# A change to a kernel

A Trainium2 kernel in raw Bass. Each change is traced through the code before it is run; then its result is given, and at the end why.

## The inputs

From the reference program:

~~~python
D_MODEL = 1024
BATCH = 1
SEQ = 512
DEPTH = 2
CHUNK = 64
HEAD_DIM = 64
A_HEADS = 8
A_LEFT_CHUNKS = 8
A_BAND = (A_LEFT_CHUNKS + 1) * CHUNK
REL_CLIP = 128
A_WIDTH = A_HEADS * HEAD_DIM
B_HEADS = 8
B_KV_HEADS = 2
B_WINDOW = 128
B_LEFT_CHUNKS = B_WINDOW // CHUNK - 1
B_BAND = (B_LEFT_CHUNKS + 1) * CHUNK
B_WIDTH = B_HEADS * HEAD_DIM
B_KV_WIDTH = B_KV_HEADS * HEAD_DIM
N_BRANCHES = 2
IN_COLS = 3 * A_WIDTH + B_WIDTH + 2 * B_KV_WIDTH + N_BRANCHES * D_MODEL
D_FF = 2816
N_EXPERTS = 8
TOP_K = 2
D_FF_EXPERT = 1408
N_DENSE = (DEPTH + 1) // 2
N_MOE = DEPTH // 2
EPS = 1e-6
NEG_INF = -1e30
kernel_name = "hybrid_chunk_relpos_swa_sink_moe"
_drawn_inputs = setup_inputs
def setup_inputs(seed: int = 0) -> dict:
    key = jax.random.key(seed)
    ks = jax.random.split(key, 20)
    def nrm(k, shape, scale):
        return jax.random.normal(k, shape, jnp.float32) * scale
    return {
        "x": nrm(ks[0], (BATCH, SEQ, D_MODEL), 1.0),
        "norm_mix": 1.0 + nrm(ks[1], (DEPTH, D_MODEL), 0.05),
        "w_in": nrm(ks[2], (DEPTH, D_MODEL, IN_COLS), D_MODEL ** -0.5),
        "b_gate": nrm(ks[3], (DEPTH, N_BRANCHES * D_MODEL), 0.1),
        "rel_bias": nrm(ks[4], (DEPTH, A_HEADS, 2 * REL_CLIP + 1), 0.1),
        "sinks": nrm(ks[5], (DEPTH, B_HEADS), 0.5),
        "w_branch_a": nrm(ks[6], (DEPTH, A_WIDTH, D_MODEL), A_WIDTH ** -0.5),
        "w_branch_b": nrm(ks[7], (DEPTH, B_WIDTH, D_MODEL), B_WIDTH ** -0.5),
        "w_out": nrm(ks[8], (DEPTH, D_MODEL, D_MODEL), D_MODEL ** -0.5),
        "norm_ffn": 1.0 + nrm(ks[9], (DEPTH, D_MODEL), 0.05),
        "ffn_w_gate": nrm(ks[10], (N_DENSE, D_MODEL, D_FF), D_MODEL ** -0.5),
        "ffn_w_up": nrm(ks[11], (N_DENSE, D_MODEL, D_FF), D_MODEL ** -0.5),
        "ffn_w_down": nrm(ks[12], (N_DENSE, D_FF, D_MODEL), D_FF ** -0.5),
        "w_router": nrm(ks[13], (N_MOE, D_MODEL, N_EXPERTS), D_MODEL ** -0.5),
        "moe_w_gate": nrm(ks[14], (N_MOE, N_EXPERTS, D_MODEL, D_FF_EXPERT), D_MODEL ** -0.5),
        "moe_w_up": nrm(ks[15], (N_MOE, N_EXPERTS, D_MODEL, D_FF_EXPERT), D_MODEL ** -0.5),
        "moe_w_down": nrm(ks[16], (N_MOE, N_EXPERTS, D_FF_EXPERT, D_MODEL), D_FF_EXPERT ** -0.5),
        "norm_final": 1.0 + nrm(ks[17], (D_MODEL,), 0.05),
    }
def setup_inputs(seed=0):
    import zlib
    import numpy as np
    out = dict(_drawn_inputs(seed))
    spreads = {}
    factors = {'b_gate': 3.989, 'rel_bias': 2.921, 'sinks': 3.804}
    for name, (base, spread) in spreads.items():
        noise = np.random.default_rng([zlib.crc32(name.encode()), seed]).standard_normal(out[name].shape)
        drawn = base * np.exp(spread * noise) if base else spread * noise
        out[name] = __import__('jax').numpy.asarray(drawn.astype(out[name].dtype))
    for name, factor in factors.items():
        out[name] = (out[name] * factor).astype(out[name].dtype)
    return out
~~~

## The kernel

This version passes the check below. Parts that the changes do not touch are left out, as marked.

~~~python
from contextlib import ExitStack
import concourse.bass as bass
from concourse import mybir
F32 = mybir.dt.float32
F32R = mybir.dt.float32r
BF16 = mybir.dt.bfloat16
U32 = mybir.dt.uint32
I32 = mybir.dt.int32
ALU = mybir.AluOpType
ACT = mybir.ActivationFunctionType
AX = mybir.AxisListType
P = 128
D = 1024
T = 512
DEPTH = 2
KD = D // P
TT = T // P
# ... lines 18 to 44 left out
EXPERTS = 8
# ... lines 46 to 52 left out
SLOTS = 2
TAIL = P // 2
CAP = P + TAIL
ROUNDS = -(-T // CAP)
LISTS = ROUNDS * EXPERTS * SLOTS
PAD_H, PAD_Y = T, 2 * T
LOOP_SLOT = 16
def build_kernel(nc, xT, g_mix, w_in, b_gate, rel_ext, sinks, w_a, w_b, w_out, g_ffn, w_gu, w_down, w_router,
                 moe_gu, moe_down, g_ffn_row, g_final_row, out):
    ctx = ExitStack()
    with ctx:
        def sb(name, shape, dt=F32, where=ctx):
            return where.enter_context(nc.sbuf_tensor(name, shape, dt))
        def sem(name):
            return ctx.enter_context(nc.semaphore(name))
# ... lines 68 to 75 left out
        rinv = sb("rinv", [P, 2 * DEPTH, TT])
# ... lines 77 to 87 left out
        gates = sb("gates", [P, N_GATE, T], F32, gated_place)
        gated_place.close()
        merged_place = ExitStack()
        merged = sb("merged", [P, N_GATE, T], F32R, merged_place)
        merged_place.close()
        k_hi = sb("k_hi", [P, HEADS, T], F32R, attn)
        k_lo = sb("k_lo", [P, HEADS, T], F32R, attn)
        kb_hi = sb("kb_hi", [P, 2, T], F32R, attn)
        kb_lo = sb("kb_lo", [P, 2, T], F32R, attn)
        q_both = sb("q_both", [P, 2 * HEADS, T], F32R, attn)
        v_both = sb("v_both", [P, TT, 2 * N_V, P], F32R, attn)
        probs = sb("probs", [P, 2, T], F32, attn)
        pT_hi = sb("pT_hi", [P, PT_BLOCKS, P], F32R, attn)
        pT_lo = sb("pT_lo", [P, PT_BLOCKS, P], F32R, attn)
        bias = norm[:, 0:2 * P]
        bias_t = sb("bias_t", [P, 2, T + 1], F32, attn)
        y_other = sb("y_other", [P, T], F32, attn)
        y_sum = sb("y_sum", [P, T], F32, attn)
        alibi = sb("alibi", [P, 2 * P], F32, attn)
        far = sb("far", [P, DEPTH, HEADS], F32, attn)
        sink = sb("sink", [P, DEPTH, HEADS], F32, attn)
        nfar = sb("nfar", [P, DEPTH, HEADS], F32, attn)
        bg = sb("bg", [P, DEPTH, N_GATE], F32, attn)
        stat = sb("stat", [P, 6, 4], F32, attn)
        attn.close()
        ffn = ExitStack()
        a_hi = sb("a_hi", [P, KF, T], F32R, ffn)
        a_lo = sb("a_lo", [P, KF, T], F32R, ffn)
        silu = sb("silu", [P, 2, T], F32, ffn)
        act = sb("act", [P, 2, T], F32, ffn)
        ffn.close()
        routed = ExitStack()
        x_rows = sb("x_rows", [P, TT, D], F32, routed)
        h_rows = sb("h_rows", [P, TT, D], F32, routed)
        m_raw = sb("m_raw", [P, M_EARLY, UNIT], F32, routed)
        m_hi = sb("m_hi", [P, M_SPL - 1, UNIT], F32R, routed)
        m_lo = sb("m_lo", [P, M_SPL - 1, UNIT], F32R, routed)
        gf_row = sb("gf_row", [P, D], F32, routed)
        rt = sb("rt", [P, 14, TT, EXPERTS], F32, routed)
        r1 = sb("r1", [P, 12, TT], F32, routed)
# ... lines 128 to 134 stand in the diff
        in_column = sb("in_column", [P, 2 * TT, LISTS], F32, routed)
        row_hit = sb("row_hit", [P, 2 * TT, P], F32R, routed)
        entry_hit = sb("entry_hit", [P, 2 * TT, LISTS, 2], F32R, routed)
        lists = sb("lists", [P, LISTS, 2], U32, routed)
        last_row = sb("last_row", [P, SLOTS, TT], F32, routed)
        last_gate = sb("last_gate", [P, TT], F32, routed)
        tile_base = sb("tile_base", [P, TT], F32, routed)
        counts = sb("counts", [P, EXPERTS], I32, routed)
        most = sb("most", [P, 1], I32, routed)
        routed.close()
        dense.close()
        expert = ExitStack()
        m_raw_last = sb("m_raw_last", [P, UNIT], F32, expert)
        m_hi_last = sb("m_hi_last", [P, UNIT], F32R, expert)
        m_lo_last = sb("m_lo_last", [P, UNIT], F32R, expert)
        y_last_lo = sb("y_last_lo", [P, D], F32R, expert)
        xg = sb("xg", [P, SLOTS, D], F32, expert)
        xt_hi = sb("xt_hi", [P, KD, P], F32R, expert)
        xt_lo = sb("xt_lo", [P, KD, P], F32R, expert)
        xt_both = sb("xt_both", [P, KD, P], F32R, expert)
        m_silu = sb("m_silu", [P, SLOTS, T], F32, expert)
        m_act = sb("m_act", [P, SLOTS, T], F32, expert)
        at_hi = sb("at_hi", [P, KFE, P], F32R, expert)
        at_lo = sb("at_lo", [P, KFE, P], F32R, expert)
        at_both = sb("at_both", [P, KFE, P], F32R, expert)
        m_other = sb("m_other", [TAIL, 2, T], F32, expert)
        y_stage = sb("y_stage", [P, SLOTS, D], F32, expert)
        expert.close()
        logits_T = y_stage[0:2 * EXPERTS, 0, 0:T]
        flat = lambda tile: tile[:].rearrange("p f c -> p (f c)")[:, 0:D]
        last_parts = ((flat(at_hi), flat(at_lo)), (flat(at_both), y_last_lo[:]))
        last_hit = row_hit[:].rearrange("p (s t) c -> p s t c", s=SLOTS)
        def raw_of(u):
            b = u % M_RAW
            return m_raw[:, b, :] if b < M_EARLY else h_rows[:, b - M_EARLY, :] if b < M_EARLY + TT else m_raw_last[:]
        def hi_of(u):
            return m_hi[:, u % M_SPL, :] if u % M_SPL < M_SPL - 1 else m_hi_last[:]
        def lo_part(u):
            return m_lo[:, u % M_SPL, :] if u % M_SPL < M_SPL - 1 else m_lo_last[:]
        def y_of(t, c):
            return raw_of(2 * M_RAW + 2 * t + c)
# ... lines 176 to 186 left out
        gains_in, small_in = sem("gains_in"), sem("small_in")
        x_in = [sem(f"x_in{k}") for k in range(KD)]
        basics, consts = sem("basics"), sem("consts")
        const_step = sem("const_step")
        drained_act, drained_dve = sem("drained_act"), sem("drained_dve")
        x_updated, squared, summed = sem("x_updated"), sem("squared"), sem("summed")
        mean_ready, norm_root, rinv_ready = (sem(n) for n in ("mean_ready", "norm_root", "rinv_ready"))
        rms_ready, h_hi_ready, h_lo_ready = sem("rms_ready"), sem("h_hi_ready"), sem("h_lo_ready")
        kq_scaled, kq_hi_ready = sem("kq_scaled"), sem("kq_hi_ready")
        gate_scaled, ffn_scaled, up_scaled = sem("gate_scaled"), sem("ffn_scaled"), sem("up_scaled")
        vT_scaled, vT_turned, v_hi_ready, v_lo_ready = sem("vT_scaled"), sem("vT_turned"), sem("v_hi_ready"), sem("v_lo_ready")
        bias_in, bias_masked, bias_ready = sem("bias_in"), sem("bias_masked"), sem("bias_ready")
        k_doubled = sem("k_doubled")
        scores_ready, nmax_ready = sem("scores_ready"), sem("nmax_ready")
        exp_ready, rcp_ready, probs_ready, sink_column = sem("exp_ready"), sem("rcp_ready"), sem("probs_ready"), sem("sink_column")
        pT_ready, pT_hi_ready, pT_lo_ready, pv_done = sem("pT_ready"), sem("pT_hi_ready"), sem("pT_lo_ready"), sem("pv_done")
        y_moved, y_added, y_hi_ready, y_lo_ready = sem("y_moved"), sem("y_added"), sem("y_hi_ready"), sem("y_lo_ready")
        gated, merged32, merged_hi, merged_lo = sem("gated"), sem("merged32"), sem("merged_hi"), sem("merged_lo")
        silu_ready, act_ready, a_hi_ready, a_lo_ready = sem("silu_ready"), sem("act_ready"), sem("a_hi_ready"), sem("a_lo_ready")
        out_sent = sem("out_sent")
        m_full = [sem(f"m_full{i}") for i in range(M_RAW)]
        m_hi_ready, m_lo_ready, m_done = sem("m_hi_ready"), sem("m_lo_ready"), sem("m_done")
        rows_turned, rows_copied = sem("rows_turned"), sem("rows_copied")
        h32_ready = sem("h32_ready")
        logits_ready, logits_turned = sem("logits_ready"), sem("logits_turned")
        gap_ready, gap_exp = sem("gap_ready"), sem("gap_exp")
        route_consts, route_step, picks_ready, ranks_ready = sem("route_consts"), sem("route_step"), sem("picks_ready"), sem("ranks_ready")
        places_ready, lists_summed, lists_ready, counts_ready = sem("places_ready"), sem("lists_summed"), sem("lists_ready"), sem("counts_ready")
        pool_step = sem("pool_step")
        rows_in = sem("rows_in")
        zero_row_sent, h_row_sent = sem("zero_row_sent"), sem("h_row_sent")
        xg_in = [sem("xg_in0"), sem("xg_in1")]
        xt_turned, xt_hi_ready, xt_lo_ready = sem("xt_turned"), sem("xt_hi_ready"), sem("xt_lo_ready")
        m_silu_ready, m_act_ready = sem("m_silu_ready"), sem("m_act_ready")
        at_turned, at_hi_ready, at_lo_ready = sem("at_turned"), sem("at_hi_ready"), sem("at_lo_ready")
        y_copied = sem("y_copied")
        tail_clear, tail_moved, tail_summed, tail_up = sem("tail_clear"), sem("tail_moved"), sem("tail_summed"), sem("tail_up")
        y_sent = [sem("y_sent0"), sem("y_sent1")]
        stage_free = sem("stage_free")
        moe_done = sem("moe_done")
# ... lines 227 to 232 stand in the diff
        N_SMALL = 5
        def expert_units():
            for c, nb in enumerate(CHUNKS):
                for what in ("gate", "up"):
                    for j in range(4):
                        yield what, c, j, 2 * nb * P
            for f in range(KFE - 1):
                yield "down", 0, f, D
            for half in range(2):
                yield "down", half * T, KFE - 1, T
        UNITS = list(expert_units())
        assert len(UNITS) == M_UNITS and M_UNITS % M_RAW == 0 and M_UNITS % M_SPL == 0 and M_UNITS == 3 * M_RAW
        CHUNK_END = {c: {w: max(u for u, x in enumerate(UNITS) if x[0] == w and x[1] == c) for w in ("gate", "up")}
                     for c in range(len(CHUNKS))}
        Y_BANKS = (6, 2)
        DOWN0 = M_UNITS - N_DOWN_E
        def down_turns(j, slots):
            if j < KFE - 1:
                turns = [(0, j, (0, 1)), (1, j - 1, (0, 1))]
            elif j == KFE - 1:
                turns = [(0, KFE - 1, (0,))]
            else:
                turns = [(0, KFE - 1, (1,)), (1, KFE - 2, (0, 1)), (1, KFE - 1, (0, 1))]
            return [(sl, f, part) for sl, f, part in turns if sl < slots and f >= 0]
        def down_unit(f, half):
            return (DOWN0 + f, half * T) if f < KFE - 1 else (DOWN0 + f + half, 0)
        SOON = SLOTS * EXPERTS
        def h32(k):
            if k < 2:
                return gf_row[:, k * T:(k + 1) * T]
            n = MIX_START[DEPTH - 1] + U_OUT + 5 + (k - 2) // 2
            return raw[:, n % RAW, k % 2 * T:(k % 2 + 1) * T]
        H32_AT = ((0,), (1,), (), (), (2,), (3,), (4, 5, 6), (7,))
        def router_parts():
            of = w_hi[:, U_ROUTER % SPL, :].rearrange("p (k c) -> p k c", c=P)
            return of[:, :, 0:EXPERTS], of[:, :, EXPERTS:2 * EXPERTS]
        router_raw = raw[:, U_ROUTER % RAW, :].rearrange("p (k c) -> p k c", c=P)[:, :, 0:EXPERTS]
        FIRST_LOADS = ((0, 1), (2, 3), (4,), (5,), (6,))
        TURN_LATER = 2
        TURN_LAST, TURN_X = DOWN0 + 2, (DOWN0 + 4, DOWN0 + 7)
        TURNED_AT = {CHUNK_END[0]["up"] + 1 + TURN_LATER: 0, CHUNK_END[1]["up"] + 1 + TURN_LATER: 1, TURN_LAST: 2}
        N_SEC = EXPERTS
# ... lines 275 to 280 left out
        MORE_SEC = (ROUNDS - 1) * EXPERTS
# ... lines 282 to 285 left out
        def parts_of(hi, lo, both, sl, c0, c1):
            if sl == 0:
                return hi[:, c0:c1, :], lo[:, c0:c1, :]
            return both[:, c0:c1, 0:TAIL], both[:, c0:c1, TAIL:P]
        def used_columns(of, sl):
            return of if sl == 0 else of[:, :, 0:TAIL]
# ... lines 292 to 343 left out
        def _(sp):
# ... lines 345 to 348 left out
            def expert_unit(e, u):
                what, c, j, cols = UNITS[u % M_UNITS]
                src = moe_down if what == "down" else moe_gu[c]
                row = j if what == "down" else 4 * (what == "up") + j
                c0 = c if what == "down" else 0
                sp.dma_start(raw_of(u)[:, 0:cols], src[bass.ds(e, 1), row, :, c0:c0 + cols].rearrange("e p c -> p (e c)")
# ... lines 355 to 371 left out
            for layer in range(DEPTH):
# ... lines 373 to 381 left out
                for j, (which, i) in enumerate(BRANCHES):
# ... lines 383 to 390 left out
                if layer == 0:
                    for u in range(N_GU):
                        load(FFN_START + u, w_gu[u])
                        if u % 2 and u // 2 < 2 * ZERO_PIECES:
                            q = u // 2
                            sp.dma_start((y_dram, y_more)[q % 2].rearrange("(q p) d -> q p d", p=P)[q // 2].rearrange("p (r c) -> p r c", c=2 * P),
                                         bias_t[:, 0:1, 0:2 * P].to_broadcast([P, D // (2 * P), 2 * P])).then_inc(zero_sent, 16)
# ... lines 398 to 401 left out
            def weights(first, sections):
                with sp.Fori(0, sections) as i:
                    own, following = i % EXPERTS, (i + 1) % EXPERTS
# ... lines 405 to 428 left out
            def send_out():
                for j, (t, c0, c1) in enumerate(OUT_PIECES):
# ... lines 431 to 436 left out
            with sp.If(sp.value_load(most[0:1, 0:1], min_val=0, max_val=T) > CAP):
# ... lines 438 to 453 left out
        def _(pool):
# ... lines 455 to 481 left out
            def gate_lo(layer, g, half):
# ... lines 483 to 488 left out
                ins = pool.tensor_tensor(lo, raw[:, n % RAW, c0:c1], hi.bitcast(F32), ALU.subtract)
# ... lines 490 to 504 left out
            def distance_tile(layer, hh):
# ... lines 506 to 510 left out
                pool.tensor_scalar(bias_t[:, H % 2, 2 * P:T], alibi[:], -2.0 ** -(head + 1), None, ALU.mult)
# ... lines 512 to 520 left out
            def head_lo(layer, hh):
# ... lines 522 to 524 left out
                pool.tensor_tensor(y_lo[r:r + HD, :], y_sum[r:r + HD, :], y_hi[r:r + HD, :].bitcast(F32),
                                   ALU.subtract).then_inc(y_lo_ready, 1)
# ... lines 527 to 532 left out
                bias_mask(layer * HEADS + 1)
                for hh in range(-2, 2 * HEADS - 1):
                    if hh >= -1:
                        after_step(layer, 4 * hh + 8)
                        gate_lo(layer, hh + 1, 0)
                        after_step(layer, 4 * hh + 9)
                        gate_lo(layer, hh + 1, 1)
                    if hh + 4 < HEADS:
                        bias_rows(layer * HEADS + hh + 4)
                    if hh >= 0:
                        after_step(layer, 4 * hh + 10)
                        head_hi(layer, hh)
                    if hh + 4 < HEADS:
                        bias_mask(layer * HEADS + hh + 4)
                    elif hh + 4 < 2 * HEADS:
                        distance_tile(layer, hh + 4)
                    if hh >= 0:
                        after_step(layer, 4 * hh + 11)
                        head_lo(layer, hh)
            steps = [0]
            def one(ins):
                steps[0] += 1
                ins.then_inc(pool_step, 1)
                pool.wait_ge(pool_step, steps[0])
            pool.wait_ge(bias_masked, DEPTH * HEADS)
            pool.wait_ge(x_updated, 3 * KD)
            one(pool.memset(all_ones[:], 1.0))
            one(pool.memset(before[:], 1.0))
            one(pool.affine_select(out=before[:], in_=before[:], compare_op=ALU.is_gt, fill=0.0, base=0,
                                   pattern=[[1, P]], channel_multiplier=-1))
            one(pool.iota(rt[:, 0, :, :], [[0, TT], [-1, EXPERTS]], base=EXPERTS, channel_multiplier=0,
                          allow_small_or_imprecise_dtypes=True))
            one(pool.iota(rt[:, 1, :, :], [[0, TT], [SLOTS, EXPERTS]], base=0, channel_multiplier=0,
                          allow_small_or_imprecise_dtypes=True))
            for c in range(2):
                mine = slice(c * TT, (c + 1) * TT)
                one(pool.iota(entry[:, mine, 0], [[P, TT]], base=-PAD_H, channel_multiplier=1, allow_small_or_imprecise_dtypes=True))
                one(pool.iota(entry[:, mine, 1], [[2 * P, TT]], base=c - PAD_Y, channel_multiplier=2, allow_small_or_imprecise_dtypes=True))
            one(pool.iota(numbers[:], [[1, P]], base=0, channel_multiplier=0, allow_small_or_imprecise_dtypes=True))
            one(pool.iota(tile_base[:], [[-P, TT]], base=PAD_H, channel_multiplier=0, allow_small_or_imprecise_dtypes=True))
# ... lines 573 to 578 stand in the diff
            pool.wait_ge(h_row_sent, 16 * TT)
            pool.wait_ge(lists_ready, 1)
            def where_used(p, sl, second_round, move):
                rows = (P, TAIL)[sl]
                if second_round or (p < N_SEC and sl == 0):
                    move(rows)
                    return
                used = (counts[0:1, p:p + 1], P) if p < N_SEC else (most[0:1, 0:1], CAP)
                with pool.If(pool.value_load(used[0], min_val=0, max_val=T) > used[1]):
                    move(rows)
                with pool.Else():
                    move(2)
            def gather(p, second_round=False):
                for sl in range(SLOTS):
                    def rows_in_slot(n):
                        pool.indirect_dma_start(
                            out=xg[0:n, sl, :], out_offset=None, in_=h_dram,
                            in_offset=bass.IndirectOffsetOnAxis(ap=lists[0:n, SLOTS * p + sl, 0:1], axis=0)).then_inc(xg_in[sl], 16)
                    if p == 0:
                        rows_in_slot(P)
                    else:
                        where_used(p, sl, second_round, rows_in_slot)
            def sent_by(p):
                return 16 * (p if p <= LAST else p - 1)
            def next_rows(p, second_round):
                for sl in range(SLOTS):
                    pool.wait_ge(xg_in[sl], 16 * (p + 2))
                pool.wait_ge(xt_turned, 4 * (p + 2))
                gather(min(p + 2, N_SEC + MORE_SEC - 1), second_round=second_round)
            def moves(first, sections, to):
                for p in range(first, first + sections):
                    next_rows(p, first > 0)
                    for sl in range(SLOTS):
                        if p:
                            pool.wait_ge(y_sent[sl], sent_by(p))
                        pool.sem_inc(stage_free, 1)
                    for sl in range(SLOTS):
                        pool.wait_ge(y_copied, SLOTS * p + SLOTS + sl + 1)
                        where_used(p, sl, first > 0, lambda n: pool.indirect_dma_start(
                            out=to, out_offset=bass.IndirectOffsetOnAxis(ap=lists[0:n, SLOTS * p + sl, 1:2], axis=0),
# ... lines 619 to 634 left out
            def first_rows():
                pool.wait_ge(mixed, 1)
                pool.tensor_tensor(first_out, x_rows[:, 0, :], gf_row[:], ALU.mult).then_inc(scaled, 1)
            with pool.If(pool.value_load(most[0:1, 0:1], min_val=0, max_val=T) > CAP):
# ... lines 639 to 648 left out
        def _(act_):
# ... lines 650 to 676 left out
            def rows_copy(q):
# ... lines 678 to 680 left out
                if q < TT:
                    A.activation(h_rows[:, t, :], rows, ACT.Copy, scale=rinv[:, 3, t:t + 1]).then_inc(rows_copied, 1)
# ... lines 683 to 712 left out
            for layer in range(DEPTH):
# ... lines 714 to 790 left out
                for j, (which, i) in enumerate(BRANCHES):
# ... lines 792 to 854 left out
            A.activation(logits_T, ps[0:2 * EXPERTS, LOGIT_BANK, :], ACT.Copy).then_inc(logits_ready, 1)
# ... lines 856 to 859 left out
            A.wait_ge(gap_ready, 1)
            A.activation(r1[:, 3, :], r1[:, 2, :], ACT.Exp).then_inc(gap_exp, 1)
# ... lines 862 to 871 left out
            def section(i, first, slots, last=False):
# ... lines 873 to 879 left out
                for u in range(M_UNITS):
# ... lines 881 to 884 left out
                    for c in range(len(CHUNKS)):
                        if u == CHUNK_END[c]["up"] and slots > 1:
                            A.wait_ge(m_act_ready, i * 6 + (6 * first + 2 * c + 2))
                            moved(1, ps[TAIL:P, 3, 0:CHUNKS[c] * P])
# ... lines 889 to 891 left out
                    for c in range(len(CHUNKS)):
                        w = CHUNKS[c] * P
                        if u == CHUNK_END[c]["gate"]:
                            if slots > 1:
                                if c == 0:
                                    A.wait_ge(y_copied, i * SLOTS + (SLOTS * first + SLOTS))
                                moved(0, ps[TAIL:P, 1, 0:w])
                            A.wait_ge(m_act_ready, i * 6 + (6 * first + 2 * c + 1))
                            A.activation(m_silu[:, 0, 0:w], ps[:, 0, 0:w], ACT.Silu).then_inc(m_silu_ready, SLOTS // slots)
                            if slots > 1:
                                A.wait_ge(tail_summed, i * len(CHUNKS) + (len(CHUNKS) * first + c + 1))
                                A.activation(m_silu[0:TAIL, 1, 0:w], m_silu[0:TAIL, 1, 0:w], ACT.Silu).then_inc(m_silu_ready, 1)
# ... lines 904 to 920 left out
                if slots > 1:
                    A.activation(m_other[:].rearrange("p b c -> p (b c)"),
                                 ps[TAIL:P, Y_BANKS[1]:Y_BANKS[1] + 2, :].rearrange("p b c -> p (b c)"),
# ... lines 924 to 926 left out
            def norm_rows():
                warm_root()
                A.wait_ge(stage_free, SLOTS * N_SEC)
                for t in range(TT):
                    A.wait_ge(mixed, t + 1)
                    A.activation(y_stage[:, t % 2, :], x_rows[:, t, :], ACT.Square, accum_out=r1[:, 8, t:t + 1]).then_inc(sq_ready, 1)
                    A.wait_ge(sq_ready, t + 1)
                    A.activation(r1[:, 9, t:t + 1], r1[:, 8, t:t + 1], ACT.Sqrt, scale=1.0 / D, bias=eps[:, 0:1]).then_inc(root_ready, 1)
                    if t == 1:
                        A.wait_ge(scaled, 1)
                        A.wait_ge(inv_ready, 1)
                        A.activation(first_out, first_out, ACT.Copy, scale=r1[:, 6, 0:1]).then_inc(act_out, 1)
# ... lines 939 to 945 left out
            with A.If(crowded > CAP):
# ... lines 947 to 965 left out
        def _(V):
            def split_lo(n, cols=UNIT):
                V.wait_ge(hi_ready, n + 1)
                hi, lo = split_of(n, 0, cols)
                V.tensor_tensor(lo, raw[:, n % RAW, 0:cols], hi.bitcast(F32), ALU.subtract).then_inc(lo_ready, 1)
            def expert_lo(done, u):
                cols = UNITS[u % M_UNITS][3]
                V.wait_ge(m_hi_ready, done + (u + 1))
                V.tensor_tensor(lo_part(u)[:, 0:cols], raw_of(u)[:, 0:cols], hi_of(u)[:, 0:cols].bitcast(F32),
                                ALU.subtract).then_inc(m_lo_ready, 1)
            def lo_of(out, full, hi):
                return V.tensor_tensor(out, full, hi.bitcast(F32), ALU.subtract)
            def sum_squares(i, k):
# ... lines 979 to 983 left out
                else:
                    V.wait_ge(summed, i)
                    V.tensor_tensor(norm[:], norm[:], ps[:, SQ_BANK + i % 2, :], ALU.add).then_inc(summed, 1)
            def h_split_lo(i):
                j, k = i // KD, i % KD
                V.wait_ge(h_hi_ready, i + 1)
                V.scalar_tensor_tensor(out=h_lo[:, k, :], in0=xs[:, k, :], scalar=gains[:, gain_of(j), k:k + 1],
                                       in1=h_hi[:, k, :].bitcast(F32), op0=ALU.mult, op1=ALU.subtract).then_inc(h_lo_ready, 1)
            def rms(j):
# ... lines 993 to 995 left out
                else:
                    V.reciprocal(rinv[:, j, :], root_[:]).then_inc(rinv_ready, 1)
            def scaled(out, bank):
                return V.tensor_tensor(out, ps[:, bank, :], rms_inv[:], ALU.mult)
            def small_consts():
                V.wait_ge(small_in, 16 * N_SMALL)
                V.tensor_scalar(bg[:], bg[:], 0.5, None, ALU.mult)
                V.tensor_scalar(nfar[:], far[:], -1.0, None, ALU.mult).then_inc(consts, 1)
                V.wait_ge(consts, 2)
                V.scalar_tensor_tensor(out=alibi[:], in0=alibi[:], scalar=-1.0, in1=alibi[:], op0=ALU.mult,
# ... lines 1006 to 1018 left out
            for layer in range(DEPTH):
# ... lines 1020 to 1028 left out
                for u in range(N_PROJ):
# ... lines 1030 to 1043 left out
                    for g, (own, hi, lo, other) in enumerate(halves(u)):
                        to = hi[other, :] if lo is None else lo[own, :]
                        low = V.scalar_tensor_tensor(out=to, in0=ps[own, unit_bank(u), :], scalar=SCALE if 4 <= u < 12 else 1.0,
                                                     in1=hi[own, :].bitcast(F32), op0=ALU.mult, op1=ALU.subtract)
# ... lines 1048 to 1065 left out
                for tick in range(STEPS + 6):
                    if tick < STEPS:
# ... lines 1068 to 1073 left out
                        if st["a"]:
                            V.tensor_tensor_reduce(out=sc[:, 0:nk], in0=sc[:, 0:nk], in1=bias_t[:, H % 2, T - nk:T], scale=-1.0,
                                                   scalar=-MASKED, op0=ALU.add, op1=ALU.min,
                                                   accum_out=stat[:, 1, c:c + 1]).then_inc(nmax_ready, 1)
                        else:
# ... lines 1079 to 1082 left out
                            V.tensor_tensor_reduce(out=probs[:, s % 2, 0:nk + 1], in0=sc[:, 2 * P - nk:2 * P + 1],
                                                   in1=bias_t[:, H % 2, T - nk:T + 1], scale=-1.0, scalar=-MASKED,
                                                   op0=ALU.add, op1=ALU.min, accum_out=stat[:, 1, c:c + 1]).then_inc(nmax_ready, 1)
                    if tick == 1:
                        v_lo(N_V - 1)
                    if 1 <= tick < STEPS + 1:
# ... lines 1089 to 1093 left out
                        V.tensor_scalar(t[:, 0:nk], t[:, 0:nk], stat[:, 5, c:c + 1], None, ALU.mult).then_inc(probs_ready, 1)
# ... lines 1095 to 1108 left out
                    if tick >= 9 and tick % 4 == 1:
# ... lines 1110 to 1116 left out
                        V.tensor_tensor(y_sum[r:r + HD, :], ps[r:r + HD, O_BANK + hh % 2, :], y_other[r:r + HD, :],
                                        ALU.add).then_inc(y_added, 1)
# ... lines 1119 to 1125 left out
                def gated_sum(i, mm):
# ... lines 1127 to 1130 left out
                    V.scalar_tensor_tensor(out=term(mm, 1), in0=gates[:, 2 * (2 * i + mm) + 1, :], scalar=1.0,
                                           in1=ps[:, zb + mm, :], op0=ALU.add, op1=ALU.mult)
                    V.scalar_tensor_tensor(out=term(mm, 0), in0=gates[:, 2 * (2 * i + mm), :], scalar=1.0,
                                           in1=ps[:, za + mm, :], op0=ALU.add, op1=ALU.mult).then_inc(gated, 1)
                def merge(i, mm):
                    m = layer * KD + 2 * i + mm
                    V.wait_ge(gated, m + 1)
                    V.tensor_tensor(term(mm, 0), term(mm, 0), term(mm, 1), ALU.add).then_inc(merged32, 1)
                def merge_lo(i, mm):
                    m = layer * KD + 2 * i + mm
                    V.wait_ge(merged_hi, m + 1)
                    V.scalar_tensor_tensor(out=merged[:, 2 * (2 * i + mm) + 1, :], in0=term(mm, 0), scalar=0.5,
                                           in1=merged[:, 2 * (2 * i + mm), :].bitcast(F32), op0=ALU.mult,
                                           op1=ALU.subtract).then_inc(merged_lo, 1)
                for j, (which, i) in enumerate(BRANCHES):
# ... lines 1146 to 1168 left out
                for u in range(N_OUT):
                    n = n0 + U_OUT + u
                    if layer == DEPTH - 1 and n + 2 == last:
                        V.wait_ge(hi_ready, last + 1)
                        V.tensor_tensor(router_parts()[1], router_raw, router_parts()[0].bitcast(F32), ALU.subtract).then_inc(lo_ready, 1)
# ... lines 1174 to 1176 left out
                    V.tensor_tensor(xs[:, u, :], xs[:, u, :], ps[:, T_BANK + n % 2, :], ALU.add).then_inc(x_updated, 1)
# ... lines 1178 to 1186 left out
                if layer == 0:
                    split_lo(FFN_START + 2)
                    V.wait_ge(rms_ready, norm_i + 2)
                    for u in range(N_GU):
# ... lines 1191 to 1195 left out
                        else:
                            if f >= 2:
                                V.wait_ge(a_lo_ready, f - 1)
                            scaled(act[:, f % 2, :], UNIT_BANKS[u % 4]).then_inc(up_scaled, 1)
                        if u:
                            split_lo(n + 2)
                        if u % 2 == 1:
                            V.wait_ge(silu_ready, f + 1)
                            V.wait_ge(up_scaled, f + 1)
                            V.tensor_tensor(act[:, f % 2, :], silu[:, f % 2, :], act[:, f % 2, :], ALU.mult).then_inc(act_ready, 1)
                            V.wait_ge(a_hi_ready, f + 1)
                            lo_of(a_lo[:, f, :], act[:, f % 2, :], a_hi[:, f, :]).then_inc(a_lo_ready, 1)
                    for u in range(N_DOWN):
                        n = FFN_START + N_GU + u
                        if (u + 2) % 3 == 2 and u + 2 < N_DOWN:
                            split_lo(n + 2, DOWN_TILES[2] * P)
                        else:
                            split_lo(n + 2)
                        if u % 3 == 2:
                            m = u // 3
                            V.wait_ge(unit_done, n + 1)
                            V.tensor_tensor(xs[:, m, :], xs[:, m, :], ps[:, m % 2, :], ALU.add).then_inc(x_updated, 1)
                            if u == N_DOWN - 1:
                                h_split_lo(2 * KD + m)
                                sum_squares(2 * KD + m, m)
                            else:
                                sum_squares(2 * KD + m, m)
                                h_split_lo(2 * KD + m)
            V.sem_inc(m_act_ready, SLOTS)
            V.sem_inc(at_lo_ready, SLOTS)
            steps = [0]
            def link(ins):
                steps[0] += 1
                ins.then_inc(route_step, 1)
                V.wait_ge(route_step, steps[0])
            def each(a):
                return a.unsqueeze(2).to_broadcast([P, TT, EXPERTS])
            V.wait_ge(route_consts, 1)
            rank8, twice_e, lg, hit, key, first_, second, rest = (rt[:, j, :, :] for j in range(8))
            both, of_both, of_both_e = rt[:, 5:7, :, :], rt[:, 8:10, :, :], rt[:, 10:12, :, :]
# ... lines 1236 to 1243 stand in the diff
                link(V.tensor_tensor(key, hit, rank8, ALU.mult))
                link(V.tensor_reduce(r1[:, 6, :], key, AX.X, ALU.max))
                link(V.tensor_tensor(chosen, key, each(r1[:, 6, :]), ALU.is_equal))
            largest(lg, first_, r1[:, 0, :])
# ... lines 1248 to 1270 stand in the diff
            def entries(c, c0, c1):
                mine = slice(c * TT, (c + 1) * TT)
                return V.tensor_tensor(entry_hit[:, mine, c0:c1, :], in_column[:, mine, c0:c1].unsqueeze(3).to_broadcast([P, TT, c1 - c0, 2]),
                                       entry[:, mine, :].unsqueeze(2).to_broadcast([P, TT, c1 - c0, 2]), ALU.mult)
            columns(0, SOON)
            V.wait_ge(rows_turned, TT)
            for c in range(2):
                mine = slice(c * TT, (c + 1) * TT)
                entries(c, 0, SOON)
                V.tensor_tensor(row_hit[:, mine, :], numbers[:].unsqueeze(1).to_broadcast([P, TT, P]),
                                row[:, mine].unsqueeze(2).to_broadcast([P, TT, P]), ALU.is_equal).then_inc(places_ready, 1)
            V.tensor_copy(counts[:], ps[:, 3, 64:64 + EXPERTS])
            link(V.tensor_reduce(most[:], ps[:, 3, 64:64 + EXPERTS], AX.X, ALU.max))
            V.sem_inc(counts_ready, 1)
            V.wait_ge(lists_summed, 1)
            sums = ps[:, 2, 0:2 * SOON].rearrange("p (c i) -> p c i", i=2)
            V.tensor_scalar(lists[:, 0:SOON, 0], sums[:, :, 0], float(PAD_H), None, ALU.add)
            link(V.tensor_scalar(lists[:, 0:SOON, 1], sums[:, :, 1], float(PAD_Y), None, ALU.add))
            V.sem_inc(lists_ready, 1)
            columns(SOON, LISTS)
            entries(0, SOON, LISTS)
            entries(1, SOON, LISTS).then_inc(places_ready, 1)
            V.wait_ge(gap_exp, 1)
            link(V.tensor_scalar(r1[:, 2, :], r1[:, 3, :], 1.0, None, ALU.add))
            link(V.reciprocal(r1[:, 4, :], r1[:, 2, :]))
            link(V.tensor_tensor(r1[:, 5, :], r1[:, 4, :], r1[:, 3, :], ALU.mult))
            V.wait_ge(lists_summed, 2)
            later = ps[:, 3, 0:2 * (LISTS - SOON)].rearrange("p (c i) -> p c i", i=2)
            V.tensor_scalar(lists[:, SOON:LISTS, 0], later[:, :, 0], float(PAD_H), None, ALU.add)
            link(V.tensor_scalar(lists[:, SOON:LISTS, 1], later[:, :, 1], float(PAD_Y), None, ALU.add))
            V.sem_inc(lists_ready, 1)
            expert_lo(0, M_SPL - 1)
            V.tensor_tensor(last_row[:, 0, :], tile_base[:], sums[:, SLOTS * LAST, 0:1].to_broadcast([P, TT]), ALU.add)
            tail_row = sums[0:TAIL, SLOTS * LAST + 1, 0:1].to_broadcast([TAIL, TT])
            V.tensor_tensor(last_row[0:TAIL, 1, :], tile_base[0:TAIL, :], tail_row, ALU.add)
            V.tensor_tensor(last_row[TAIL:P, 1, :], tile_base[0:TAIL, :], tail_row, ALU.add)
            V.tensor_tensor(r1[:, 10, :], first_[:, :, LAST], r1[:, 4, :], ALU.mult)
            link(V.tensor_tensor(r1[:, 11, :], second[:, :, LAST], r1[:, 5, :], ALU.mult))
            V.tensor_tensor(last_gate[:], r1[:, 10, :], r1[:, 11, :], ALU.add)
            def turned_x(done, sl):
# ... lines 1311 to 1320 left out
            def mix(t, c, base):
# ... lines 1322 to 1324 left out
                V.scalar_tensor_tensor(out=x_rows[:, t, :], in0=y_of(t, c), scalar=r1[:, 4 + c, t:t + 1],
                                       in1=x_rows[:, t, :], op0=ALU.mult, op1=ALU.add).then_inc(premixed, 1)
            def section(i, first, slots, last=False):
                moves0 = T_MOVES * first
                for u in range(M_UNITS):
                    for c in range(len(CHUNKS)):
                        w = CHUNKS[c] * P
                        if u == CHUNK_END[c]["gate"] and slots > 1:
                            V.wait_ge(tail_moved, i * T_MOVES + (moves0 + 2 * c + 1))
                            V.tensor_tensor(m_silu[0:TAIL, 1, 0:w], ps[0:TAIL, 1, 0:w], m_other[:, 0, 0:w],
                                            ALU.add).then_inc(tail_summed, 1)
                        if u == CHUNK_END[c]["up"]:
# ... lines 1337 to 1339 left out
                            V.tensor_tensor(m_act[:, 0, 0:w], m_silu[:, 0, 0:w], ps[:, 2, 0:w],
                                            ALU.mult).then_inc(m_act_ready, SLOTS // slots)
                            if slots > 1:
                                V.wait_ge(at_turned, i * 6 + (6 * first + 2 * c + 2))
                                V.wait_ge(tail_moved, i * T_MOVES + (moves0 + 2 * c + 2))
                                V.tensor_tensor(m_act[0:TAIL, 1, 0:w], ps[0:TAIL, 3, 0:w], m_other[:, 1, 0:w],
                                                ALU.add).then_inc(tail_up, 1)
                                V.wait_ge(tail_up, i * len(CHUNKS) + (len(CHUNKS) * first + c + 1))
                                V.wait_ge(m_silu_ready, i * 6 + (6 * first + SLOTS + 2 * c + 2))
                                V.tensor_tensor(m_act[0:TAIL, 1, 0:w], m_silu[0:TAIL, 1, 0:w], m_act[0:TAIL, 1, 0:w],
                                                ALU.mult).then_inc(m_act_ready, 1)
# ... lines 1351 to 1374 left out
                if slots > 1:
                    V.wait_ge(stage_free, i * SLOTS + (SLOTS * first + 2))
                    V.wait_ge(tail_moved, i * T_MOVES + (moves0 + T_MOVES))
                    V.tensor_tensor(y_stage[0:TAIL, 1, :], ps[0:TAIL, Y_BANKS[1]:Y_BANKS[1] + 2, :].rearrange("p b c -> p (b c)"),
                                    m_other[:].rearrange("p b c -> p (b c)"), ALU.add).then_inc(y_copied, 1)
# ... lines 1380 to 1382 left out
            def place(t):
                V.wait_ge(placed, t + 1)
                return V.scalar_tensor_tensor(out=x_rows[:, t, :], in0=placed_rows(t), scalar=last_gate[:, t:t + 1],
                                              in1=x_rows[:, t, :], op0=ALU.mult, op1=ALU.add)
            def inverse(t):
                V.wait_ge(root_ready, t + 1)
                V.reciprocal(r1[:, 6, t:t + 1], r1[:, 9, t:t + 1]).then_inc(inv_ready, 1)
            def finish(j):
                t, c0, c1 = OUT_PIECES[j]
                V.wait_ge(inv_ready, t + 1)
                V.scalar_tensor_tensor(out=x_rows[:, t, c0:c1], in0=x_rows[:, t, c0:c1], scalar=r1[:, 6, t:t + 1],
                                       in1=gf_row[:, c0:c1], op0=ALU.mult, op1=ALU.mult).then_inc(dve_out, 1)
# ... lines 1395 to 1418 left out
            with V.If(crowded > CAP):
# ... lines 1420 to 1449 left out
        def _(E):
# ... lines 1451 to 1457 left out
            def keep_warm(n, bank=IDLE_BANK):
                for _ in range(n):
                    E.matmul(ps[:, bank, :], idle[:], idle[:].unsqueeze(1).to_broadcast([P, TT, P]), start=True, stop=True)
# ... lines 1461 to 1525 left out
            for layer in range(DEPTH):
# ... lines 1527 to 1573 left out
                for tick in range(STEPS + 4):
# ... lines 1575 to 1612 left out
                    if 4 <= tick:
# ... lines 1614 to 1622 left out
                        for j, (kt, b, q, nq) in enumerate(products):
# ... lines 1624 to 1636 left out
                for j, (which, i) in enumerate(BRANCHES):
# ... lines 1638 to 1690 left out
            for k in range(KD):
                both = w_hi[:, U_ROUTER % SPL, k * P:k * P + 2 * EXPERTS]
                E.wait_ge(h_lo_ready, 3 * KD + k + 1)
                E.matmul(ps[0:2 * EXPERTS, LOGIT_BANK, :], both, h_hi[:, k, :], start=k == 0, stop=False)
                mm = E.matmul(ps[0:2 * EXPERTS, LOGIT_BANK, :], both, h_lo[:, k, :], start=False, stop=k == KD - 1)
# ... lines 1696 to 1698 left out
            for t in range(TT):
                tr = E.transpose(ps[:, 2, t * P:t * P + 2 * EXPERTS], logits_T[:, t * P:(t + 1) * P], ident[0:2 * EXPERTS, 0:2 * EXPERTS])
# ... lines 1701 to 1707 left out
            for t in range(TT):
                for b in range(t + 1):
                    E.matmul(ps[:, 3, t * EXPERTS:(t + 1) * EXPERTS], before[:] if b == t else all_ones[:], picks[:, b, :],
                             start=b == 0, stop=b == t)
            for b in range(TT):
                mm = E.matmul(ps[:, 3, 64:64 + EXPERTS], all_ones[:], picks[:, b, :], start=b == 0, stop=b == TT - 1)
# ... lines 1714 to 1737 left out
            def one_pass(i, first, slots, turn_next=True, opening=False):
# ... lines 1739 to 1777 left out
                for u, (what, c, j, cols) in enumerate(UNITS):
# ... lines 1779 to 1795 left out
                    else:
                        for sl, f, part in down_turns(u - DOWN0, slots):
# ... lines 1798 to 1801 left out
                            for half in part:
                                n, col = down_unit(f, half)
                                mm = products(ps[:, Y_BANKS[sl] + half, :], at_hi, at_lo, at_both, sl, f, n,
                                              col, T, f == 0, f == KFE - 1)
# ... lines 1806 to 1857 left out
            with E.If(E.value_load(most[0:1, 0:1], min_val=0, max_val=T) > CAP):
# ... lines 1859 to 1875 left out
    both = lambda fn, w: f(np.stack([fn(np.asarray(w)[l]) for l in range(2)]))
# ... lines 1877 to 1917 left out
~~~

## The check

Each version is built for the chip and then run in the instruction-level simulator with its race detector on. The run must end, and the outputs must be finite and agree with the reference within bounds. A version can fail by a data race, a semaphore race, a deadlock, NaN or inf, wrong values, a read of memory that it has not written, or a refusal by the build. The simulator fills memory that was never written with NaN and refuses most reads of bytes that still belong to an earlier tile.

## Change 1, to the kernel above

~~~diff
--- before.py
+++ after.py
@@ -128,7 +128,11 @@
         picks = sb("picks", [P, TT, EXPERTS], BF16, routed)
         before = sb("before", [P, P], BF16, routed)
         all_ones = sb("all_ones", [P, P], BF16, routed)
-        spot = sb("spot", [P, 10, 2 * TT], F32, routed)
+        spot = sb("spot", [P, 2, 2 * TT], F32, routed)
+        passed = sb("passed", [P, 4, 2 * TT], F32, routed)
+        moved_by = sb("moved_by", [P, 2, 5, 2 * TT], F32, routed)
+        limits = sb("limits", [P, 4], F32, routed)
+        steps_by = sb("steps_by", [P, 2, 4], F32, routed)
         entry = sb("entry", [P, 2 * TT, 2], F32, routed)
         zeros = sb("zeros", [1, D], F32, routed)
         numbers = sb("numbers", [P, P], F32, routed)
@@ -227,6 +231,7 @@
         rel_copied = [sem("rel_copied0"), sem("rel_copied1")]
         zero_sent, mix_open, premixed = sem("zero_sent"), sem("mix_open"), sem("premixed")
         y0_done = sem("y0_done")
+        limits_ready = sem("limits_ready")
         last_rows_ready, last_hi, last_lo, placed, kept = (sem(n) for n in ("last_rows_ready", "last_hi", "last_lo", "placed", "kept"))
         y_back = [sem(f"y_back{m}") for m in range(2 * TT)]
         mixed, mix_step, sq_ready, root_ready, inv_ready, scaled, act_out, dve_out = sem("mixed"), sem("mix_step"), sem("sq_ready"), sem("root_ready"), sem("inv_ready"), sem("scaled"), sem("act_out"), sem("dve_out")
@@ -573,6 +578,11 @@
             pool.sem_inc(route_consts, 1)
             one(pool.memset(zeros[:], 0.0))
             pool.dma_start(h_dram[T:T + 1, :], zeros[:]).then_inc(zero_row_sent, 16)
+            for j, at in enumerate((P, CAP, CAP + P, 2 * CAP)):
+                pool.memset(limits[:, j:j + 1], float(at)).then_inc(limits_ready, 1)
+                pool.memset(steps_by[:, 0, j:j + 1], -float(TAIL if j % 2 else P)).then_inc(limits_ready, 1)
+                pool.memset(steps_by[:, 1, j:j + 1], float(SLOTS * EXPERTS - 1 if j % 2 else 1)).then_inc(limits_ready, 1)
+            pool.wait_ge(limits_ready, 12)
             pool.wait_ge(rows_turned, TT)
             pool.memset(m_act[TAIL:P, 1, :], 0.0).then_inc(tail_clear, 1)
             pool.wait_ge(zero_row_sent, 16)
@@ -1236,8 +1246,7 @@
             V.wait_ge(logits_turned, 1)
             V.wait_ge(rinv_ready, 1)
             halves_of = ps[:, 2, :].rearrange("p (t c) -> p t c", c=P)[:, :, 0:2 * EXPERTS].rearrange("p t (i e) -> p t e i", e=EXPERTS)
-            link(V.tensor_reduce(key, halves_of, AX.X, ALU.add))
-            link(V.tensor_tensor(lg, key, each(rinv[:, 3, :]), ALU.mult))
+            link(V.tensor_reduce(lg, halves_of, AX.X, ALU.add))
             def largest(values, chosen, top):
                 link(V.tensor_reduce(top, values, AX.X, ALU.max))
                 link(V.tensor_tensor(hit, values, each(top), ALU.is_equal))
@@ -1248,23 +1257,22 @@
             link(V.scalar_tensor_tensor(out=rest, in0=first_, scalar=-3.0e38, in1=lg, op0=ALU.mult, op1=ALU.add))
             largest(rest, second, r1[:, 1, :])
             V.tensor_tensor(picks[:], first_, second, ALU.add).then_inc(picks_ready, 1)
-            V.tensor_tensor(r1[:, 2, :], r1[:, 1, :], r1[:, 0, :], ALU.subtract).then_inc(gap_ready, 1)
-            rank, col, row, past1, past2, past3, past4, tails, rounds, col0 = (spot[:, j, :] for j in range(10))
+            V.tensor_tensor(r1[:, 7, :], r1[:, 1, :], r1[:, 0, :], ALU.subtract)
+            row, col = spot[:, 0, :], spot[:, 1, :]
+            rank, col0 = moved_by[:, 0, 4, :], moved_by[:, 1, 4, :]
             link(V.tensor_tensor(of_both_e, both, twice_e.unsqueeze(1).to_broadcast([P, 2, TT, EXPERTS]), ALU.mult))
             link(V.tensor_reduce(col0, of_both_e, AX.X, ALU.add))
+            V.tensor_tensor(r1[:, 2, :], r1[:, 7, :], rinv[:, 3, :], ALU.mult).then_inc(gap_ready, 1)
+            V.wait_ge(limits_ready, 12)
             V.wait_ge(ranks_ready, 1)
             ranks = ps[:, 3, 0:TT * EXPERTS].rearrange("p (t e) -> p t e", e=EXPERTS)
             link(V.tensor_tensor(of_both, both, ranks.unsqueeze(1).to_broadcast([P, 2, TT, EXPERTS]), ALU.mult))
             link(V.tensor_reduce(rank, of_both, AX.X, ALU.add))
-            for at, past in ((P, past1), (CAP, past2), (CAP + P, past3)):
-                V.tensor_scalar(past, rank, float(at), None, ALU.is_ge)
-            link(V.tensor_scalar(past4, rank, float(2 * CAP), None, ALU.is_ge))
-            V.tensor_tensor(tails, past1, past3, ALU.add)
-            link(V.tensor_tensor(rounds, past2, past4, ALU.add))
-            V.scalar_tensor_tensor(out=col, in0=rounds, scalar=float(SLOTS * EXPERTS - 1), in1=col0, op0=ALU.mult, op1=ALU.add)
-            link(V.scalar_tensor_tensor(out=row, in0=tails, scalar=-float(P), in1=rank, op0=ALU.mult, op1=ALU.add))
-            V.tensor_tensor(col, col, tails, ALU.add)
-            link(V.scalar_tensor_tensor(out=row, in0=rounds, scalar=-float(TAIL), in1=row, op0=ALU.mult, op1=ALU.add))
+            link(V.tensor_tensor(passed[:], rank.unsqueeze(1).to_broadcast([P, 4, 2 * TT]),
+                                 limits[:].unsqueeze(2).to_broadcast([P, 4, 2 * TT]), ALU.is_ge))
+            link(V.tensor_tensor(moved_by[:, :, 0:4, :], passed[:].unsqueeze(1).to_broadcast([P, 2, 4, 2 * TT]),
+                                 steps_by[:].unsqueeze(3).to_broadcast([P, 2, 4, 2 * TT]), ALU.mult))
+            link(V.tensor_reduce(spot[:], moved_by[:].rearrange("p i f c -> p i c f"), AX.X, ALU.add))
             def columns(c0, c1):
                 link(V.tensor_tensor(in_column[:, :, c0:c1], numbers[:, c0:c1].unsqueeze(1).to_broadcast([P, 2 * TT, c1 - c0]),
                                      col.unsqueeze(2).to_broadcast([P, 2 * TT, c1 - c0]), ALU.is_equal))
~~~

### Trace

1. The diff, in order.
   - Allocation: `spot` shrinks from [P,10,8] to [P,2,8]. `passed` [P,4,8], `moved_by` [P,2,5,8], `limits` [P,4] and `steps_by` [P,2,4] are new, all F32 in `routed`.
   - Semaphores: `limits_ready` is new.
   - Pool: twelve memsets of [P,1] into `limits` and `steps_by`, each +1 on `limits_ready`, then a wait for 12.
   - Vector, logits: `lg` is reduced straight from PSUM bank 2. The multiply by `rinv[:, 3, :]` is gone here.
   - Vector, gap: the raw difference goes to `r1[:, 7, :]`. The product with `rinv` goes to `r1[:, 2, :]` and signals `gap_ready` after two links.
   - Vector, places: eleven small operations become one compare, one multiply and one reduce. `rank` and `col0` now live in `moved_by[:, 0, 4, :]` and `moved_by[:, 1, 4, :]`; `row` and `col` are `spot[:, 0, :]` and `spot[:, 1, :]`.

2. Space. Before: 10*8*4 = 320 bytes per partition. After: 64 + 128 + 320 + 16 + 32 = 560, a growth of 240 bytes, apart from any padding. `RAW`, `M_SPL` and several allocations are left out, so the total cannot be formed. Tiles from `entry` onward shift by this small amount. `expert` opens after `routed.close()` and `dense.close()`, and its start does not depend on the size of `spot`.

3. Do the new Pool writes hit live attention bytes, since `routed` reuses the place of `attn`? The memsets stand after `pool.wait_ge(x_updated, 3 * KD)`, which is 24. The increments are 8 for layer 0's output projection, 8 for its dense FFN and 8 for layer 1's output projection. Value 24 therefore comes after the last projection, downstream of all attention work. `bias_masked` at DEPTH*HEADS is also waited for. The new tiles and the shifted ones are first written behind those waits or later in routing on Vector, which issued the x updates itself.

4. `limits_ready`. The loop has j = 0..3 with three increments each: 3, 6, 9, 12. Vector waits for 12, the full count, so no partial set can meet it. Nothing printed clears it or increments it elsewhere. Each memset carries its own completion increment, and Pool's eight cores finishing apart is covered, because the Trainium skill's GPSIMD page has an instruction complete only when all eight cores are done.

5. Can the new waits lock? Before the memsets Pool needs `bias_masked`, `x_updated` and its own `pool_step` values; it has already raised `route_consts`. None needs anything Vector does after `V.wait_ge(limits_ready, 12)`. Pool's own wait for 12 is met by the memsets just issued. Vector's later wait for `ranks_ready` depends on Tensor, which needs `picks`, signalled earlier. Scalar's `A.wait_ge(gap_ready, 1)` now waits for two extra Vector links, neither of which needs Scalar. No cycle is visible.

6. Unscaled `lg`. `rinv[:, 3, t]` is one positive factor per token, so the order of the eight logits in a token is unchanged. `first_ * -3.0e38 + lg` still removes the winner: with a router logit of ordinary size the sum stays inside the fp32 range. Only near ties within rounding could differ. `largest` writes `r1[:, 6, :]`, `hit` and `key`, while `lg` is rt index 2, so scratch does not overwrite it.

7. Is the gap still scaled once? `r1[:, 7, :]` = second - first, raw. Multiplication by `rinv` gives the former difference up to rounding, in `r1[:, 2, :]`. Scalar exponentiates that. Any left-out reader of raw `lg`, `r1[:, 0, :]` or `r1[:, 1, :]` cannot be checked; the printed gate weights use only `r1[:, 3, :]`.

8. Is `r1[:, 7, :]` read before it lands? Its writer has no increment, and the Trainium skill's Vector page says a same-engine read after write is unsafe when consecutive and unwaited. Here two linked operations follow, each with `V.wait_ge(route_step, steps[0])`. Vector's queue is strict FIFO, and the same page says that a semaphore or one intervening Vector operation removes the stale read; here there are both. `rinv` is covered by `V.wait_ge(rinv_ready, 1)`, which stays in front. `r1[:, 2, :]` is rewritten only after `V.wait_ge(gap_exp, 1)`.

9. Order in the places chain. `col0` is linked, `rank` is linked, `passed` is linked, `moved_by[:, :, 0:4, :]` is linked, and `spot` is linked before `columns` reads `col`. `limits` and `steps_by` are behind the wait for 12. The removed block carried no cross-engine wait; `ranks_ready` remains.

10. Shapes. Compare: output [P,4,8], `rank` with strides 0,1, `limits` with strides 1,0. Multiply: output strides 40,8,1; `passed` 0,8,1; `steps_by` 4,1,0, all [P,2,4,8]. That is three free dimensions, the same count as the `of_both` product and `entries` use. Reduce: `p i f c -> p i c f` gives [P,2,8,5] with strides 40,1,8 and output [P,2,8], like the [P,4,8,2] reduce of `halves_of`. Partitions come from dim 0 alone. `rank` is still [P,8] contiguous as the reduce output. Everything is F32 in SBUF, so no low-precision accumulation arises.

11. Is every element of the reduce written? f = 0..3 for both i come from the multiply, while f = 4 comes from `rank` (i = 0) and `col0` (i = 1). All 80 elements per partition are covered.

12. Values. Limits are 128, 192, 320, 384. Row steps for j = 0..3 are -128, -64, -128, -64; column steps are 1, 15, 1, 15.
    - Rank 5: row 5, col `col0`.
    - Rank 150: row 22, col `col0`+1. The old code: tails 1, rounds 0, the same.
    - Rank 200: row 200-128-64 = 8, col +16. Old: tails 1, rounds 1, 15+1 = 16.
    - Rank 330: row 330-128-64-128 = 10, col +17. Old: tails 2, rounds 1, 17.
    - Rank 511: row 511-384 = 127, col +32, below LISTS = 3*8*2 = 48.
    
    All are small integers, exact in fp32.

13. Remaining names. `past1`..`past4`, `tails` and `rounds` vanish, and no printed line after the hunk reads them. The printed semaphores number under the 256 on the core, of which some are reserved, although some declarations are left out. PSUM bank 2 is read by one Vector reduce as before, and bank 3 by the same `ranks` read.

14. Weighing. The riskiest new access is Vector's read of Pool-written `limits` and `steps_by`, closed by `V.wait_ge(limits_ready, 12)` against exactly twelve increments. Next is `r1[:, 7, :]`, closed by two links. What remains is unseen space and left-out readers. The forecast is that the version passes.

Verdict before the run: it passes the check (chance of passing: 91 in 100).

### Result

The version passed the check. It also gave the right result on a Trainium2 chip.

## Why change 1 passed

A near version failed with a data race:

~~~text
RaceCondition: Serialization hazard (Pool instruction with Q7 core 4 writing SBUF partitions 64-79 then Pool instruction with Q7 core 0 writing SBUF partitions 64-79): the earlier instruction is Pool instruction #269 and engine Pool is only synchronized with Pool instructions through #256 when the current instruction issues; two Q7 cores both reading, or both writing, the same 16 SBUF partitions at the same time can corrupt data and hang the Pool engine (seen on trn2 hardware). Make the Pool engine wait for the earlier instruction's completion before it issues the current one.
Earlier instruction:
[cut]
~~~

From that version to this one:

~~~diff
--- before.py
+++ after.py
@@ -583,4 +583,5 @@
                 pool.memset(steps_by[:, 0, j:j + 1], -float(TAIL if j % 2 else P)).then_inc(limits_ready, 1)
                 pool.memset(steps_by[:, 1, j:j + 1], float(SLOTS * EXPERTS - 1 if j % 2 else 1)).then_inc(limits_ready, 1)
+            pool.wait_ge(limits_ready, 12)
             pool.wait_ge(rows_turned, TT)
             pool.memset(m_act[TAIL:P, 1, :], 0.0).then_inc(tail_clear, 1)
~~~

The easiest break is on Pool itself. The twelve new memsets into `limits` and `steps_by` start at partition 0, so core 4 writes partitions 64-79. The next printed Pool compute instruction is `pool.memset(m_act[TAIL:P, 1, :], 0.0)`. It starts at partition 64, and since cores are counted from the operand's start, core 0 writes 64-79. `pool.wait_ge(limits_ready, 12)` makes Pool wait until all twelve memsets have completed.

The near version differs only by lacking that line. Its message says that core 4 writes 64-79, then core 0 writes 64-79, with Pool synchronized with itself only through #256 when #269 is the earlier instruction. The message as printed is cut before naming the instructions, but #269 is likely the last new memset and the later one likely the `m_act` memset. The different buffers do not matter: the message's rule concerns two cores on the same 16 partitions. `pool.wait_ge(rows_turned, TT)` does not wait for the memsets, and Vector's own wait for 12 does not hold Pool.

Before the change, `one(pool.memset(zeros[:], 0.0))` ended with a wait on `pool_step`, so no earlier compute instruction was left open. The new memsets bypass `one`. Among themselves they share start partition 0, hence the same core map. The rule comes from the message; the GPSIMD page supports it in that consecutive Pool instructions are not a barrier between cores.

The trace in hindsight. The forecast was right, but the trace did not reach the main risk. Step 1 listed Pool's wait for 12 and step 5 found it free of deadlock, while step 4 counted only Vector's wait; no step compared the memsets with the following `m_act` memset at start partition 64. Step 14 credited Vector's wait alone, which the near version kept.

One step is false. Step 1: "eleven small operations become one compare"; the removed block has ten: four compares, two adds for `tails` and `rounds`, and four updates of `col` and `row`.

Steps 8 to 12 rightly close the Vector chain, shapes, coverage and values. Step 2 (space), step 7 (other readers of raw logits) and step 13 (semaphore total) rested on left-out lines; the pass settles these doubts for the check.

To carry over. When unwaited Pool instructions are added, compare their start partitions with those of the later Pool instructions, up to Pool's wait for their completion.
